# A change to a kernel

A Trainium2 kernel in Tile. Each change is traced through the code before it is run; then its result is given, and at the end why.

## The inputs

From the reference program:

~~~python
D_MODEL = 1024
BATCH = 1
SEQ = 512
DEPTH = 1
DEC_BATCH = 1
DEC_SEQ = 256
PAST_LEN = 128
N_META = 16
NORM_EPS = 1e-6
SSM_WIDTH = D_MODEL // 2
SSM_GROUP = 16
SSM_GROUPS = SSM_WIDTH // SSM_GROUP
SSM_STATE = 64
SSM_DT_MIN = 1e-3
SSM_DT_MAX = 1e-1
RET_HEADS = 4
RET_QK_DIM = 128
RET_V_DIM = 2 * RET_QK_DIM
RET_QK_WIDTH = RET_HEADS * RET_QK_DIM
RET_V_WIDTH = RET_HEADS * RET_V_DIM
RET_CHUNK = 128
ROPE_BASE = 10000.0
D_FF = ((-(-8 * D_MODEL // 3) + 255) // 256) * 256
IN_SPLITS = (SSM_WIDTH, RET_QK_WIDTH, RET_QK_WIDTH, RET_V_WIDTH, RET_V_WIDTH, D_MODEL, D_MODEL)
IN_WIDTH = sum(IN_SPLITS)
IN_SPLIT_POINTS = tuple(sum(IN_SPLITS[:i + 1]) for i in range(len(IN_SPLITS) - 1))
kernel_name = "hybrid_s5_retention_encoder"
_drawn_inputs = setup_inputs
def setup_inputs(seed: int = 0) -> dict:
    key = jax.random.key(seed)
    ks = jax.random.split(key, 24)
    f32 = jnp.float32
    def normal(k, shape):
        return jax.random.normal(k, shape, f32)
    def dense(k, fan_in, fan_out):
        return normal(k, (DEPTH, fan_in, fan_out)) * fan_in ** -0.5
    def gain(k, shape):
        return 1.0 + 0.02 * normal(k, shape)
    ssm_shape = (DEPTH, 2, SSM_GROUPS, SSM_STATE)
    b_shape = (DEPTH, 2, SSM_GROUPS, SSM_STATE, SSM_GROUP)
    c_shape = (DEPTH, 2, SSM_GROUPS, SSM_GROUP, SSM_STATE)
    n_idx = jnp.arange(SSM_STATE, dtype=f32)
    heads = jnp.arange(RET_HEADS, dtype=f32)
    decay_init = jnp.log(2.0 ** (5.0 + heads) - 1.0)
    return {
        "x_prompt": normal(ks[0], (BATCH, SEQ, D_MODEL)),
        "x_sample": normal(ks[1], (DEC_BATCH, DEC_SEQ, D_MODEL)),
        "meta_tokens": 0.5 * normal(ks[2], (N_META, D_MODEL)),
        "norm_mix_g": gain(ks[3], (DEPTH, D_MODEL)),
        "w_in": dense(ks[4], D_MODEL, IN_WIDTH),
        "ssm_lam_re": -0.5 + 0.01 * normal(ks[5], ssm_shape),
        "ssm_lam_im": jnp.pi * n_idx + 0.01 * normal(ks[6], ssm_shape),
        "ssm_log_step": jax.random.uniform(ks[7], (DEPTH, 2, SSM_GROUPS), f32,
                                           math.log(SSM_DT_MIN), math.log(SSM_DT_MAX)),
        "ssm_b_re": normal(ks[8], b_shape) * (2 * SSM_GROUP) ** -0.5,
        "ssm_b_im": normal(ks[9], b_shape) * (2 * SSM_GROUP) ** -0.5,
        "ssm_c_re": 0.5 * normal(ks[10], c_shape),
        "ssm_c_im": 0.5 * normal(ks[11], c_shape),
        "ssm_d": normal(ks[12], (DEPTH, SSM_WIDTH)),
        "w_ssm_glu": dense(ks[13], SSM_WIDTH, 2 * D_MODEL),
        "ret_decay_logit": decay_init + 0.01 * normal(ks[14], (DEPTH, 2, RET_HEADS)),
        "w_ret_out": dense(ks[15], RET_V_WIDTH, D_MODEL),
        "w_out": dense(ks[16], D_MODEL, D_MODEL),
        "norm_ffn_g": gain(ks[17], (DEPTH, D_MODEL)),
        "w_ffn_in": dense(ks[18], D_MODEL, 2 * D_FF),
        "w_ffn_out": dense(ks[19], D_FF, D_MODEL),
        "norm_final_g": gain(ks[20], (D_MODEL,)),
    }
def setup_inputs(seed=0):
    import zlib
    import numpy as np
    out = dict(_drawn_inputs(seed))
    spreads = {}
    factors = {'norm_mix_g': 3.965, 'ssm_lam_re': 8.0, 'norm_ffn_g': 4.087, 'norm_final_g': 2.958}
    for name, (base, spread) in spreads.items():
        noise = np.random.default_rng([zlib.crc32(name.encode()), seed]).standard_normal(out[name].shape)
        drawn = base * np.exp(spread * noise) if base else spread * noise
        out[name] = jnp.asarray(drawn.astype(out[name].dtype))
    for name, factor in factors.items():
        out[name] = (out[name] * factor).astype(out[name].dtype)
    return out
~~~

## The kernel

This version passes the check below. Parts that the changes do not touch are left out, as marked.

~~~python
import math
from collections import deque
import concourse.bass as bass
import concourse.tile as tile
from concourse import mybir
from concourse.masks import make_identity
F32 = mybir.dt.float32
F32R = mybir.dt.float32r
I32 = mybir.dt.int32
AF = mybir.ActivationFunctionType
ALU = mybir.AluOpType
PSUM = bass.MemoryType.PSUM
DRAM = bass.MemoryType.DRAM
D = 1024
NM = 16
SP = 512
SS = 256
NT = SP + SS
NA = NT + NM
KT = D // 128
H = 4
DV = 256
G = 32
DFF = 2816
KF = DFF // 128
EPS = 1e-6
MAGIC = 12582912.0
QSCALE = 128 ** -0.5
SPILL = 10
WR = 3
WH = 6
EARLY = (1, 2)
AH = 6
WARM = 24
NPLAIN = 20
NC = 3
PV = ((1, 0, 0, 1), (0, 1, 0, 0), (0, 1, 1, 0), (0, 1, 0, 1))
ZR = (1, 0, 0, 1)
PL = {3: (0, 1, 1, 0), 5: (0, 1, 0, 0), 6: (0, 0, 0, 0)}
PLAN = (2, 1, 1, 1, 1, 1)
VLP = (0, 1, 2)
SEQ = 'KS VM A F Z0 V0 B F KT QD F V1 C F KL V2 D F S2 F VL F ST KU F KR F O2 S1 QL ZL F Z2 F O1 S0 QU F Z1 DL QR F O0 QS F'
HALF = 3.84
E_T = (0, 0.5)
R_T = (12, 0.8)
D_T = (10, 0.6)
X_T = (38, 1.5)
S_T = (8, 6.0)
T_FREE = 72
C_DT = 3.308
Y_T = (72, 3.91)
XB = 4
XG = "VPPPPPP"
DMA = "x0 p x1 x2 g f0 f1 f2 w0 x3 x4 f3 w1 x5 f4 x6 f5 f6 w2 b c"
START = "r0 r1 r2 s11 d0 d1 m0 h0 g1 d2 l0 g2 m1 h1 w0 l1 m2 h2 l2 r3 u0 d3 w1 g3 r4 d4 m3 h3 g4 l3 u1 m4 h4 r5 d5 l4 g5 r6 d6 w2 m5 h5 l5 u2 g6 m6 h6 l6"
def build(nc, tc, I, O):
    V = nc.vector
    A = nc.scalar
    P = nc.gpsimd
    T = nc.tensor
    def pool(name, bufs=1, side=None, space=None):
        kw = {}
        if space is not None:
            kw["space"] = space
        if side is not None:
            kw["side"] = side
        if space is not DRAM:
            kw["reuse_waits"] = "tile"
        return tc.tile_pool(name=name, bufs=bufs, **kw)
    def raw(t):
        return t.bitcast(F32)
    def mm3(out, l, r, start, stop):
        T.matmul(out, l[0], r[0], start=start, stop=False)
        T.matmul(out, l[0], r[1], start=False, stop=False)
        T.matmul(out, l[1], r[0], start=False, stop=stop)
    def mm(out, l, r, start=True, stop=True):
        T.matmul(out, l, r, start=start, stop=stop)
    def tt(e, out, a, b, op):
        e.tensor_tensor(out=out, in0=a, in1=b, op=op)
    def ts(e, out, a, s1, op0, s2=None, op1=None):
        if op1 is None:
            e.tensor_scalar(out=out, in0=a, scalar1=s1, scalar2=None, op0=op0)
        else:
            e.tensor_scalar(out=out, in0=a, scalar1=s1, scalar2=s2, op0=op0, op1=op1)
    def stt(out, a, s, b, op0, op1):
        V.scalar_tensor_tensor(out=out, in0=a, scalar=s, in1=b, op0=op0, op1=op1)
    def act(out, a, f, **kw):
        A.activation(out=out, in_=a, func=f, **kw)
    C3, C4 = P, P
    MUL, ADD, SUB = ALU.mult, ALU.add, ALU.subtract
    ctx = []
    def enter(cm):
        p = cm.__enter__()
        ctx.append(cm)
        return p
    def leave(cm):
        ctx.remove(cm)
        cm.__exit__(None, None, None)
    dr = enter(pool("dr", space=DRAM))
    uscr = dr.tile([512, 8, 99], F32, name="uscr")
    yscr = dr.tile([512, 8, 97], F32, name="yscr")
    kdscr = dr.tile([G, 16, 15, 16], F32, name="kdscr")
    fbscr = dr.tile([G // 4, 128, 2, 4, 128], F32, name="fbscr")
    kqscr = dr.tile([2 * H, 128, NA], F32, name="kqscr")
    vscr = dr.tile([H, 128, 6, DV], F32, name="vscr")
    vmscr = dr.tile([H, NM, DV], F32, name="vmscr")
    zscr = dr.tile([H, 128, 6, DV], F32, name="zscr")
    tabscr = dr.tile([H, 128, 6, 256], F32, name="tabscr")
    gascr = dr.tile([KT, 128, NT], F32, name="gascr")
    gbscr = dr.tile([KT, 128, NT], F32, name="gbscr")
    pp_cm = pool("pp", bufs=2, space=PSUM)
    pp = enter(pp_cm)
    p1_cm = pool("p1", bufs=4, space=PSUM)
    p1 = enter(p1_cm)
    def pair():
        return pp.tile([128, 2, 512], F32, name="pair", tag="pair")
    def single():
        return p1.tile([128, 512], F32, name="single", tag="single")
    cp = enter(pool("cp"))
    ident = cp.tile([128, 128], F32, name="ident")
    make_identity(nc, ident)
    mhalf = cp.tile([128, 8], F32, name="mhalf")
    P.memset(mhalf, -0.5)
    zero8 = cp.tile([128, 8], F32, name="zero8")
    P.memset(zero8, 0.0)
    wk = enter(pool("wk"))
    w4_cm = pool("w4", side="right")
    w4 = enter(w4_cm)
    def load(src, p=None):
        if p is None:
            r = wk.tile([128, 1024], F32, name="wraw", tag="wraw", bufs=WR)
        else:
            r = p.tile([128, 1024], F32, name="wrax", tag="wrax")
        nc.sync.dma_start(out=r, in_=src)
        return r
    def convert(x, eng=V, p=wk, bufs=WH, tag="w"):
        hi = p.tile([128, 512], F32R, name="whi", tag=tag + "hi", bufs=bufs)
        lo = p.tile([128, 512], F32R, name="wlo", tag=tag + "lo", bufs=bufs)
        act(hi, x, AF.Copy)
        tt(eng, lo, x, raw(hi), SUB)
        return hi, lo
    def whole(src, **kw):
        box = []
        def first():
            box.append(load(src))
            return convert(box[0][:, 0:512], **kw)
        return [first, lambda: convert(box[0][:, 512:1024], **kw)]
    class Ops:
        def __init__(self, src, ahead):
            self.src, self.q, self.ahead = src, deque(), ahead
        def fill(self, n):
            while len(self.q) < n:
                f = next(self.src, None)
                if f is None:
                    return
                self.q.append(f())
        def next(self):
            self.fill(1)
            w = self.q.popleft()
            self.fill(self.ahead)
            return w
        def two(self):
            return [self.next(), self.next()]
    srcs = [I["win"][i] for i in range(44)] + [I["wro"][i] for i in range(KT)] + [I["wglu"][i] for i in range(KT)]
    raws = {}
    gp = hp = ha = pb = None
    def fetch(*js):
        for j in js:
            if j < len(srcs) and j not in raws:
                raws[j] = load(srcs[j], w4 if j % 4 == 3 else None)
    def plain(j, eng=V):
        def first():
            fetch(j, j + 1, j + 2)
            return convert(raws[j][:, 0:512], eng)
        return [first, lambda: convert(raws[j][:, 512:1024], eng)]
    def weights():
        for i in range(NPLAIN):
            yield from plain(i, P if i == 3 else V)
        for i in range(12):
            yield from units.pop(i) if i in units else pair_unit(i)
        rq = [ret_unit(44 + 2 * i) for i in range(4)]
        for op in ("p1", "p5", "p2", "p3", "p6", "p7", "p4"):
            yield from (rq[0][op], rq[1][op])
        for u in rq[2:]:
            yield from (u[op] for op in ("p1", "p2", "p5", "p3", "p6", "p7", "p4"))
        for j in range(52, len(srcs)):
            yield from plain(j)
    def ret_unit(j):
        def pieces():
            g, u = raws[j], raws[j + 1]
            return g[:, 0:512], g[:, 512:1024], u[:, 0:512], u[:, 512:1024]
        def p1():
            fetch(j, j + 1)
            a11, a12, a21, a22 = pieces()
            w = convert(a11)
            tt(P, a21, a21, a22, ADD)
            tt(P, a11, a21, a11, SUB)
            return w
        def p2():
            a11, a12, a21, a22 = pieces()
            w = convert(a12)
            tt(P, a12, a12, a11, SUB)
            return w
        def p6():
            a11, a12, a21, a22 = pieces()
            w = convert(a11)
            tt(P, a11, a22, a11, SUB)
            return w
        def p7():
            w = convert(pieces()[0])
            if j != 46:
                fetch(j + 4)
            return w
        def p4():
            w = convert(pieces()[3])
            fetch(j + 5, *((j + 6,) if j == 44 else ()))
            return w
        return {"p1": p1, "p2": p2, "p6": p6, "p7": p7, "p4": p4,
                "p3": lambda: convert(pieces()[1]), "p5": lambda: convert(pieces()[2])}
    def pair_unit(i):
        j = NPLAIN + 2 * i
        def pieces():
            g, u = raws[j], raws[j + 1]
            return g[:, 0:512], g[:, 512:1024], u[:, 0:512], u[:, 512:1024]
        def early():
            a11, a12, a21, a22 = pieces()
            tt(P, a21, a21, a22, ADD)
        early_sums[i] = early
        def p1():
            fetch(j, j + 1, j + 2)
            a11, a12, a21, a22 = pieces()
            w = convert(a11)
            if i == 0:
                early()
            tt(P, a11, a21, a11, SUB)
            return w
        def p2():
            return convert(pieces()[1])
        def p6():
            a11, a12, a21, a22 = pieces()
            w = convert(a11)
            tt(P, a12, a12, a11, SUB)
            return w
        def p3():
            a11, a12, a21, a22 = pieces()
            w = convert(a12)
            tt(P, a11, a22, a11, SUB)
            return w
        def p7():
            w = convert(pieces()[0])
            fetch(j + 4)
            return w
        def p4():
            w = convert(pieces()[3])
            if i < 11:
                if i + 1 not in early_sums:
                    units[i + 1] = pair_unit(i + 1)
                early_sums[i + 1]()
            return w
        def p5():
            w = convert(pieces()[2])
            fetch(j + 5)
            return w
        return [p1, p2, p6, p3, p7, p4, p5]
    early_sums, units = {}, {}
    def wsl(w, off, n):
        return [x[:, off % 512:off % 512 + n] for x in w[off // 512]]
    def rstd_of(ss, width, p, n=1, parts=128):
        r = p.tile([128, n], F32, name="rstd", tag="rstd", bufs=4)
        v = p.tile([128, n], F32, name="rvar", tag="rvar", bufs=4)
        y = p.tile([128, n], F32, name="rtmp", tag="rtmp", bufs=4)
# ... lines 272 to 282 left out
    def rstd_from(part, ss, p, n=1):
        r, v, y = (p.tile([128, n], F32, name=m, tag=f"{m}{n}", bufs=3) for m in ("rstd", "rvar", "rtmp"))
# ... lines 285 to 298 left out
    n1 = [n1p.tile([128, KT, NA], F32R, name=f"n1{s}") for s in ("hi", "lo")]
    sp_cm = pool("sp", side="right")
    sp = enter(sp_cm)
    lgc = cp.tile([128, 8], F32, name="lgc")
    dcols = cp.tile([128, 6, 4], F32, name="dcols")
    carry = cp.tile([128, 4], F32, name="carry")
    wm = cp.tile([16, 4], F32, name="wm")
    prm = sp.tile([128, 3, G], F32, name="prm")
    Bb = sp.tile([128, 2, G, 16], F32, name="Bb")
    Cc = sp.tile([128, 2, G, 16], F32, name="Cc")
    pwE = sp.tile([128, 2, 8, G], F32, name="pwE")
    pwF = sp.tile([128, 2, 9, G], F32, name="pwF")
    A8 = cp.tile([128, 2, 2, G], F32, name="A8")
    Dg = sp.tile([48, 16, G], F32, name="Dg")
    dcol = sp.tile([48, G], F32, name="dcol")
    eye = sp.tile([48, 16], F32, name="eye")
    nb = [0]
    tp = []
    def tmp(n=G, dt=F32):
        nb[0] += 1
        return tp[-1].tile([128, n], dt, name=f"pt{nb[0]}", tag="pt", bufs=44 if tp[-1] is x0 else 12)
# ... lines 320 to 341 left out
    def together(*gens):
        gens = list(gens)
        while gens:
            for g in list(gens):
                if next(g, gens) is gens:
                    gens.remove(g)
                else:
                    yield
    def chain(*ops):
        for f in ops:
            f()
            yield
    pw = sp.tile([128, 2, 9, G], F32, name="pw")
    def s5_params():
# ... lines 356 to 364 left out
        def magnitude():
            tt(V, mag, lr, dt, MUL)
            yield
            yield from pexp(mag, G)
# ... lines 369 to 383 left out
            def sine():
                ts(V, sn, zz, 1.0 / 362880, MUL)
                yield
                for c in (-1.0 / 5040, 1.0 / 120, -1.0 / 6):
                    stt(sn, sn, c, zz, ADD, MUL)
                    yield
                stt(sn, sn, 1.0, r, ADD, MUL)
                yield
            def cosine():
                ts(V, cs, zz, -1.0 / 3628800, MUL)
                yield
                for c in (1.0 / 40320, -1.0 / 720, 1.0 / 24, -0.5):
                    stt(cs, cs, c, zz, ADD, MUL)
                    yield
                ts(V, cs, cs, 1.0, ADD)
                yield
# ... lines 400 to 408 left out
        def denominator():
            yield from chain(
                lambda: tt(V, den, lr, lr, MUL),
                lambda: tt(V, dn, li, li, MUL),
                lambda: tt(V, den, den, dn, ADD),
                lambda: V.reciprocal(out=den, in_=den))
# ... lines 415 to 420 left out
        def powers():
            for st, n in ((1, 1), (2, 2), (4, 4)):
                ts_ = [x0.tile([128, 4, G], F32, name="pq", tag="pq", bufs=4)[:, :n] for _ in range(4)]
# ... lines 424 to 433 left out
        bts = [x0.tile([128, G, 16], F32, name="bt", tag="bt", bufs=2) for _ in range(2)]
# ... lines 435 to 465 left out
    def late_params():
        for ri in range(2):
            V.tensor_copy(out=A8[:, 0, ri, :], in_=pw[:, 0, 8, :])
            ts(V, A8[:, 1, ri, :], pw[:, 1, 8, :], 1.0 if ri == 0 else -1.0, MUL)
            V.tensor_copy(out=pwF[0:64, ri, 1:9], in_=pw[0:64, ri, 1:9, :])
            V.tensor_copy(out=pwF[64:128, ri, 1:9], in_=pw[64:128, ri, 8:0:-1, :])
        ts(P, Cc[:, 1], Cc[:, 1], -1.0, MUL)
        tt(P, Dg[32:48], eye[32:48, :, None].to_broadcast([16, 16, G]),
           dcol[32:48, None, :].to_broadcast([16, 16, G]), MUL)
# ... lines 475 to 477 left out
    braw = x0.tile([128, 2, G, 16], F32, name="braw")
    gmix = x0.tile([128, KT, 1], F32, name="gmix")
    rows = [128] * 6 + [NM]
    xts, xfs = {}, {}
    ones = x0.tile([128, 128], F32, name="ones")
    P.memset(ones, 1.0)
    def load_x(i):
        src = I["meta"]
        if i < 6:
            src = I["xp"][128 * i:128 * i + 128] if i < 4 else I["xs"][128 * (i - 4):128 * (i - 4) + 128]
        xts[i] = x0.tile([128, D], F32, name="xt", tag="xt", bufs=XB)
        nc.sync.dma_start(out=xts[i][:rows[i]], in_=src)
    def load_f(i):
        n = rows[i]
        xfs[i] = x0.tile([128, KT, 128], F32, name="xf", tag="xf", bufs=7)[:, :, :n]
        nc.sync.dma_start(out=xfs[i], in_=I["xT"][i] if i < 6 else I["mT"])
# ... lines 494 to 516 left out
    def row_scale(i):
        n = rows[i]
        ss = x0.tile([128, 1], F32, name="ss", tag="ss", bufs=4)
        act(xts[i][:n], xts[i][:n], AF.Square, accum_out=ss[:n])
        rs[i] = rstd_of(ss[:n], D, x0, 1, n)
    def spread_scale(i):
        n = rows[i]
        dg = x0.tile([128, 128], F32, name="dg", tag="dg", bufs=2)
        ts(V, dg[:n, :n], ident[:n, :n], rs[i][:, 0:1], MUL)
        rbs[i] = single()
        mm(rbs[i][:, :n], ones[:n, :], dg[:n, :n])
    def gain(i):
        n = rows[i]
        if XG[i] == "P":
            tt(P, xfs[i], xfs[i], gmix.to_broadcast([128, KT, n]), MUL)
        elif XG[i] == "A":
            for k in range(KT):
                act(xfs[i][:, k], xfs[i][:, k], AF.Copy, scale=gmix[:, k])
    def scale_row(i):
        n = rows[i]
        rb = rbs[i][:, None, :n]
        if XG[i] == "V":
            for k in range(KT):
                stt(xfs[i][:, k], xfs[i][:, k], gmix[:, k], rbs[i][:, :n], MUL, MUL)
        else:
            tt(V, xfs[i], xfs[i], rb.to_broadcast([128, KT, n]), MUL)
    def n1_part(i):
        return [x[:, :, 128 * i:128 * i + rows[i]] for x in n1]
    def n1_hi(i):
        act(n1_part(i)[0], xfs[i], AF.Copy)
    def n1_lo(i):
        hi, lo = n1_part(i)
        tt(V, lo, xfs[i], raw(hi), SUB)
    def proj_block(ps, w, c0, width, kt=KT, act_src=n1, wofs=0, by_pass=False):
        if by_pass:
            for n, (i, j) in enumerate(((0, 0), (1, 0), (0, 1))):
                for k in range(kt):
                    mm(ps[:, :width], wsl(w, wofs + k * 128, 128)[i], act_src[j][:, k, c0:c0 + width],
                       n == 0 and k == 0, n == 2 and k == kt - 1)
            return
        for k in range(kt):
            mm3(ps[:, :width], wsl(w, wofs + k * 128, 128), [x[:, k, c0:c0 + width] for x in act_src],
                k == 0, k == kt - 1)
    def banks(ps):
        return [ps[:, 0], ps[:, 1]]
    def proj_fm(ps, w, meta=0, **kw):
        for b in range(2):
            proj_block(ps[:, b], w, 384 * b, 384 + meta * b, **kw)
    ups, uws = {}, {}
    def u_block(m, b):
        if b == 0:
            ups[m] = [single(), single()] if m == 2 else banks(pair())
        proj_block(ups[m][b], uws[m], 384 * b, 384 + NM * b, by_pass=m == 0 and b == 0)
    def u_out(m):
        us = s5.tile([128, 8, 99], F32, name="us", tag="us", bufs=2)
        act(us[:, :, 66:67], zero8[:, :, None], AF.Copy)
        for blk, lo_, hi_, t0 in ((0, 0, 384, 2), (1, 0, 128, 50), (1, 128, 384, 67), (1, 384, 400, 0)):
            act(us[:, :, t0:t0 + (hi_ - lo_) // 8],
                ups[m][blk][:, lo_:hi_].rearrange("p (c t) -> p t c", t=8), AF.Copy)
        nc.sync.dma_start(out=uscr[128 * m:128 * m + 128], in_=us)
        if m % 2:
            uv = uscr[128 * (m - 1):128 * m + 128].rearrange("(g h) t c -> t h g c", h=16)
            for t in range(8):
                nc.sync.dma_start(out=Vt[16 * t:16 * t + 16, 8 * m - 8:8 * m + 8, :], in_=uv[t])
    params = s5_params()
    def step(n):
        for _ in range(n):
            next(params, None)
    calls = {"r": row_scale, "g": gain, "d": spread_scale, "m": scale_row, "h": n1_hi, "l": n1_lo,
             "s": step, "u": lambda m: u_block(m, 0), "w": lambda m: uws.update({m: ws.two()})}
    for d in START.split():
        calls[d[0]](int(d[1:]))
    u_block(0, 1)
# ... lines 590 to 596 left out
    Vt = s5.tile([128, G, 99], F32, name="Vt")
    X = s5.tile([128, 2, G, 99], F32, name="X")
    BK = 4
    NB = G // BK
    def gbank(b, pwt, t0, Bm, neg):
        gs = slice(b * BK, (b + 1) * BK)
        er9 = s5t.tile([128, BK, 9, 16], F32, name="er", tag="er", bufs=2)
        ei9 = s5t.tile([128, BK, 9, 16], F32, name="ei", tag="ei", bufs=2)
# ... lines 605 to 613 left out
        tm = s5.tile([128, BK, 8, 16], F32, name="tm", tag="tm", bufs=1)
        tn = s5t.tile([128, BK, 8, 16], F32, name="tn", tag="tn", bufs=1)
# ... lines 616 to 623 left out
    def e_lane():
        def transposed(e):
            et = s5.tile([128, 2, BK, 128], F32, name="et", tag="et", bufs=2)
            for ri in range(2):
                ps = single()
                for g in range(BK):
                    T.transpose(ps[:, g * 128:(g + 1) * 128],
                                e[ri][:, g, 1:9].rearrange("p t h -> p (t h)"), ident)
                act(et[:, ri].rearrange("p g c -> p (g c)"), ps, AF.Copy)
            return et
# ... lines 634 to 641 left out
        for b in range(NB):
# ... lines 643 to 647 left out
            et = ets.pop(b)
            for g2 in range(BK // 2):
                ps = single()
                psv = ps[:, :396].rearrange("p (g r c) -> p r g c", g=2, r=2)
                for gg in range(2):
                    g = g2 * 2 + gg
                    for ri in range(2):
                        mm(psv[:, ri, gg], et[:, ri, g, :], Vt[:, b * BK + g, :])
                gs = slice(b * BK + g2 * 2, b * BK + g2 * 2 + 2)
                act(X[0:64, :, gs, :], psv[0:64], AF.Copy)
                act(X[64:128, :, gs, 2:66], psv[64:128, :, :, 65:1:-1], AF.Copy)
# ... lines 659 to 662 left out
    def scan_lane():
        Xf = X.rearrange("p r g c -> p (r g) c")
        A8f = A8.rearrange("p k r g -> p k (r g)")
        def step(dst, src, nseq, parts):
            pr = s5.tile([128, 2, 2, 64], F32, name="prod", tag="prod", bufs=1)
            pv = pr[:parts, :nseq]
            sh = [parts, nseq, 2, 64]
            def seqs(s0):
                a = Xf[:parts, :, s0:s0 + 65 * (nseq - 1) + 1:65] if nseq > 1 else Xf[:parts, :, s0:s0 + 1]
                return a.rearrange("p x s -> p s x")
# ... lines 673 to 687 left out
    def table_lane():
        bms = [s5t.tile([128, 2, BK, 48], F32, name=f"bm{i}") for i in range(2)]
# ... lines 690 to 692 left out
        for b in range(NB + 2):
# ... lines 694 to 711 left out
            if 0 < b < NB + 1:
# ... lines 713 to 715 left out
                ks = s5t.tile([48, BK, 9, 16], F32, name="ks", tag="ks", bufs=2)
                for g2 in range(BK // 2):
                    ps = single()
                    psv = ps[:48, :288].rearrange("p (g c) -> p g c", g=2)
                    for gg in range(2):
                        g = g2 * 2 + gg
                        for ri in range(2):
                            mm(psv[:, gg], bm[:, ri, g, :],
                               f[ri][:, g].rearrange("p t h -> p (t h)"), ri == 0, ri == 1)
                    act(ks[:, g2 * 2:g2 * 2 + 2].rearrange("p g j h -> p g (j h)"), psv, AF.Copy)
                kss[b - 1] = ks
            yield
    GK = 2 * math.sqrt(2 / math.pi)
    def y_lane():
        def tables(b):
            while tabled[0] <= b:
                next(lanes["s"])
        def load_t(b2):
            tables(2 * b2 + 1)
            tg = s5.tile([128, 2 * BK, 128], F32, name="tg", tag="tg", bufs=2)
            kv = kdscr[8 * b2:8 * b2 + 8].rearrange("g h l k -> h g (l k)")
            for t in range(8):
                nc.sync.dma_start(out=tg[16 * t:16 * t + 16], in_=kv[:, :, 16 * (7 - t):16 * (15 - t)])
            return tg
        def load_f(b):
            tables(b)
            fb = s5.tile([128, 2, BK, 128], F32, name="fb", tag="et", bufs=2)
            nc.sync.dma_start(out=fb, in_=fbscr[b])
            return fb
        def carried(b):
            gs = slice(b * BK, (b + 1) * BK)
            sy = s5.tile([128, 2, BK, 97], F32, name="sy", tag="us", bufs=2)
            act(sy[0:64], X[0:64, :, gs, 1:98], AF.Copy)
            act(sy[64:128, :, :, 0:64], X[64:128, :, gs, 64:0:-1], AF.Copy)
            V.memset(sy[64:128, :, :, 64:65], 0.0)
            V.tensor_copy(out=sy[64:128, :, :, 65:97], in_=X[64:128, :, gs, 97:65:-1])
            return sy
# ... lines 753 to 760 left out
        for b in range(NB + 1):
# ... lines 762 to 776 left out
            if b > 0:
                c = b - 1
                psv = pss.pop(c)
                if c % 2 == 0:
                    yss[c // 2] = s5.tile([128, 2 * BK, 97], F32, name="ys", tag="ys", bufs=2)
                ys = yss[c // 2]
                t1 = s5.tile([128, BK, 97], F32, name="gt1", tag="tm", bufs=1)
# ... lines 784 to 826 left out
    def ret_tables():
        def rt(tag):
            return s5.tile([128, 2, 256], F32, name="rt", tag=tag, bufs=2)
        for h in range(H):
            def dc(j):
                return dcols[:, j, h:h + 1]
# ... lines 833 to 852 left out
    KH = [slice(0, 4), slice(4, 8)]
    TH = [slice(0, 384), slice(384, 768)]
    def quarter(r, c):
        return [x[:, KH[r], TH[c]] for x in n1]
    B11, B21, T1, T2, B22, T3, T4 = range(7)
    nops = {B11: quarter(0, 0), B21: quarter(1, 0), B22: quarter(1, 1), T1: quarter(0, 1)}
    def rsum(out, op, c, eng):
        hi, lo = (raw(x[:, c]) for x in nops[op])
        tt(eng, out, hi, lo, ADD)
    def n1_split(op, c, x, eng=V):
        hi, lo = nops[op]
        act(hi[:, c], x, AF.Copy)
        tt(eng, lo[:, c], x, raw(hi[:, c]), SUB)
    def sums_lane():
        for c in range(4):
            x, y = (tc_.tile([128, 384], F32, name=n, tag=n) for n in ("sx", "sy"))
# ... lines 869 to 882 left out
    dlg = s5.tile([128, 8], F32, name="dlg")
    midx = s5.tile([16, 1], F32, name="midx")
    rel = s5.tile([128, 2, 256], F32, name="rel")
    jrow = s5.tile([128, 256], F32, name="jrow")
# ... lines 887 to 889 left out
    def spread(name, t0, dt, n):
        return [(t0 + dt * i, name) for i in range(n)]
# ... lines 892 to 894 left out
    def passed(t):
        clock[0] += t
        while events and events[0][0] <= clock[0] + 0.01:
            run_event(events.popleft()[1])
    cms = {}
    def run_event(name):
        nonlocal tn1, tc_
        if name == "free":
# ... lines 903 to 909 left out
            for op in (T4, T3, T2):
                nops[op] = [tn1.tile([128, 4, 384], F32R, name=f"n1t{op}{x}") for x in ("hi", "lo")]
# ... lines 912 to 917 left out
    def bank():
        return pb.tile([128, 512], F32, name="bank", tag="bank")
    def small(name, bufs=1):
        return gp.tile([128, 384], F32, name=name, tag=name, bufs=bufs)
    def product(op, ops, kt=4):
        w = ws.next()
        ps = bank()[:, :384]
        for k in range(kt):
            mm3(ps, [x[:, k * 128:(k + 1) * 128] for x in w], [x[:, k, :] for x in ops[op]], k == 0, k == kt - 1)
        return ps
    def gate_pair(i, done):
        def prod(op):
            return product(op, nops)
        q1, u1, u2 = small("q1"), small("u1"), small("u2")
        act(q1, prod(B11), AF.Copy)
        yield
# ... lines 934 to 936 left out
        yield
        tt(V, u1, prod(T2), q1, ADD)
        yield
        c12 = small("c", NC)
        tt(V, c12, prod(B22), u1, ADD)
        yield
        tt(V, u2, prod(T3), u1, ADD)
        yield
        c21 = small("c", NC)
        tt(V, c21, prod(T4), u2, ADD)
        done(i, 1, 0, c21)
        yield
# ... lines 949 to 951 left out
        done(i, 0, 1, c12)
        tt(V, c22, p5, u2, ADD)
        done(i, 1, 1, c22)
        yield
    def gate_done(i, r, c, x):
        act(x, x, AF.Sigmoid)
        nc.sync.dma_start(out=(gbscr if r else gascr)[i][:, TH[c]], in_=x)
    def gate_pairs():
        for i in range(KT):
            yield from gate_pair(i, gate_done)
    st = [dict() for _ in range(H)]
    def hilo(name, shape, src, eng=V, p=None):
        p = p or hp
        hi = p.tile(shape, F32R, name=name + "hi", tag=name + "hi")
        lo = p.tile(shape, F32R, name=name + "lo", tag=name + "lo")
        act(hi, src, AF.Copy)
        tt(eng, lo, src, raw(hi), SUB)
        return hi, lo
    def tab(h, name, j, bufs=1, p=None):
        t = (p or hp).tile([128, 2, 256], F32, name=name, tag=name, bufs=bufs)
        nc.sync.dma_start(out=t, in_=tabscr[h][:, 2 * j:2 * j + 2])
        return t
    def rotated(i, n):
        x = (hp if i % 2 else ha).tile([128, NA], F32, name="kr", tag="qr" if i % 2 else "kr", bufs=1 + i % 2)
        s = ha.tile([128, NA], F32, name="sw", tag="sw", bufs=1)
        nc.sync.dma_start(out=x[:, :n], in_=kqscr[i][:, :n])
        nc.sync.dma_start(out=s[0:64, :n], in_=kqscr[i][64:128, :n])
        nc.sync.dma_start(out=s[64:128, :n], in_=kqscr[i][0:64, :n])
        return x[:, :n], s[:, :n]
    def turn(x, s):
        for a, z, c in ((0, SP, 0), (SP, NT, 0), (NT, x.shape[1], SP)):
            if z > a:
                tt(P, s[:, a:z], s[:, a:z], tabs[1][:, c:c + z - a], MUL)
                tt(V, x[:, a:z], x[:, a:z], tabs[0][:, c:c + z - a], MUL)
    def k_load(h):
        if h < H:
            st[h]["kr"], st[h]["ks"] = rotated(2 * h, NA)
            st[h]["kw"] = tab(h, "wk", 2, p=ha)
    def k_turn(h):
        if h < H:
            turn(st[h]["kr"], st[h]["ks"])
    def k_rope(h):
        if h < H:
            kr = st[h]["kr"]
            tt(V, kr, kr, st[h]["ks"], ADD)
            kwT = st[h]["kw"].rearrange("p a b -> p (a b)")
            tt(P, kwT, kr[:, 0:SP], kwT, MUL)
            st[h]["kwT"] = kwT
    def k_split(h):
        st[h]["k"] = hilo("kT", [128, NT], st[h]["kr"][:, :NT])
    def q_load(h):
        if h < H:
            st[h]["qr"], st[h]["qs"] = rotated(2 * h + 1, NT)
            st[h]["wq"] = tab(h, "wq", 1, 2)
    def dm_load(h):
        if h < H:
            st[h]["dm"] = tab(h, "dm", 0)
    def q_turn(h):
        if h < H:
            turn(st[h]["qr"], st[h]["qs"])
    def q_rope(h):
        if h < H:
            tt(V, st[h]["qr"], st[h]["qr"], st[h]["qs"], ADD)
    def q_split(h):
        if h < H:
            st[h]["q"] = hilo("qT", [128, NT], st[h]["qr"])
    def q_decay(h):
        qr, wq = st[h]["qr"], st[h]["wq"]
        tt(P, wq[:, 1], qr[:, 0:256], wq[:, 1], MUL)
        qf = qr.rearrange("p (n c) -> p n c", n=3)
        tt(P, qf, qf, wq[:, 0:1].to_broadcast([128, 3, 256]), MUL)
        st[h]["qf"], st[h]["qb"] = qf, wq[:, 1]
    VP = (2, 0, 1)
    def vr():
        return ha.tile([128, 2, DV], F32, name="vr", tag="vr", bufs=2)
    def vm_load(h):
        if h < H:
            st[h]["vmr"] = vr()[:NM, 0]
            nc.sync.dma_start(out=st[h]["vmr"], in_=vmscr[h])
    def v_load(h, i):
        if h < H:
            st[h]["vr", i] = vr()
            nc.sync.dma_start(out=st[h]["vr", i], in_=vscr[h][:, 2 * VP[i]:2 * VP[i] + 2])
    def vm_split(h):
        st[h]["vm"] = hilo("vm", [16, DV], st[h]["vmr"], p=ha)
        v_load(h, 1)
    def v_split(h, i):
        if i == 0:
            st[h]["v"] = [hp.tile([128, 6, DV], F32R, name=n, tag=n) for n in ("vhi", "vlo")]
        j = 2 * VP[i]
        vhi, vlo = (x[:, j:j + 2] for x in st[h]["v"])
        act(vhi, st[h]["vr", i], AF.Copy)
        tt(P if i in VLP else V, vlo, st[h]["vr", i], raw(vhi), SUB)
        if i == 0:
            v_load(h, 2)
    def k_states(h):
        kr, kwT = st[h]["kr"], st[h]["kwT"]
        ps = bank()
        for j in range(4):
            T.transpose(ps[:, j * 128:(j + 1) * 128], kwT[:, j * 128:(j + 1) * 128], ident)
        kw = hilo("kw", [128, 512], ps, p=ha)
        ps = bank()
        T.transpose(ps[:16, :128], kr[:, NT:], ident)
        kmw = ha.tile([16, 128], F32, name="kmw", tag="kmw")
        ts(V, kmw, ps[:16, :128], wm[:, h:h + 1], MUL)
        st[h]["kw"] = kw
        st[h]["km"] = hilo("km", [16, 128], kmw, p=ha)
    def states(h):
        vhi, vlo = st[h]["v"]
        kw = st[h]["kw"]
        S0 = hp.tile([128, DV], F32, name="S0", tag="S0")
        S1 = hp.tile([128, DV], F32, name="S1", tag="S1")
        Sb = hp.tile([128, DV], F32, name="Sb", tag="Sb")
# ... lines 1065 to 1075 left out
    def scores(h, ch):
        khl, qhl, dm = st[h]["k"], st[h]["q"], st[h]["dm"]
        ps = bank()
        for s_ in range(2):
            k0 = 256 * ch + 128 * s_
            mm3(ps[:, s_ * 256:(s_ + 1) * 256], [x[:, k0:k0 + 128] for x in khl],
                [x[:, 256 * ch:256 * ch + 256] for x in qhl], True, True)
        sr = hp.tile([128, 512], F32, name="sr", tag="sr", bufs=1)
        tt(V, sr, ps, dm.rearrange("p a b -> p (a b)"), MUL)
        st[h]["s", ch] = hilo("sT", [128, 512], sr)
    def outs(h, ch):
# ... lines 1087 to 1100 left out
        ss = hp.tile([128, 2], F32, name="ssr", tag="ssr", bufs=3)
        zo = hp.tile([128, 2, DV], F32, name="zo", tag="zo", bufs=1)
# ... lines 1103 to 1105 left out
    def z_out(h, ch):
        zo, po, r = st[h]["z", ch]
        for ct in range(2):
            ts(V, zo[:, ct], po[:, ct * 256:(ct + 1) * 256], r[:, ct:ct + 1], MUL)
        nc.sync.dma_start(out=zscr[h][:, 2 * ch:2 * ch + 2], in_=zo)
    filler = gate_pairs()
    def f(n=1):
        for _ in range(n):
            next(filler, None)
    t1s = {}
    def t1_sum(c, eng):
        x = small(("q1", "u1", "u2")[c]) if c < 3 else hp.tile([128, 512], F32, name="sr", tag="sr", bufs=1)[:, :384]
        b1 = hp.tile([128, 2, DV], F32, name="zo", tag="zo", bufs=1).rearrange("p a b -> p (a b)")[:, :384]
        rsum(x, T1, c, eng)
        rsum(b1, B11, c, eng)
        tt(eng, x, x, b1, SUB)
        t1s[c] = x
    def b_start():
# ... lines 1124 to 1136 left out
        tabs.extend(ha.tile([128, SP + NM], F32, name=n) for n in ("cosT", "sinT"))
# ... lines 1138 to 1164 left out
    def stage():
        return s5.tile([128, NA], F32, name="sgst", tag="sgst", bufs=2)
# ... lines 1167 to 1224 left out
    def plain_units():
        for i in range(2 * H):
            yield from kq_unit(i)
        for h in range(H - 1):
            yield from v_unit(h)
# ... lines 1230 to 1256 left out
    def z_load(h):
        if h < H:
            z = g2.tile([128, 6, DV], F32, name="z", tag="z", bufs=2)
            nc.sync.dma_start(out=z, in_=zscr[h])
            zs[h] = z
    zs = {}
    g2 = None
    def z_start():
        nonlocal g2
        leave(cms["ha"])
        cms["g2"] = pool("g2", side="right")
        g2 = enter(cms["g2"])
        z_load(0)
        z_load(1)
    def t1_split(h, c):
        if h == 0:
            n1_split(T1, c, t1s[c])
# ... lines 1274 to 1294 left out
    def operand(p, op):
        return [p.tile([128, 4, 384], F32R, name=f"z{op}{x}") for x in ("hi", "lo")]
# ... lines 1297 to 1318 left out
    def z_split(op, k, x, eng=V):
        hi, lo = (t[:, k] for t in zops[op])
        act(hi, x, AF.Copy)
        tt(eng, lo, x, raw(hi), SUB)
    todo = []
    def g_done(h, r, c, x):
        s = g2.tile([128, 384], F32, name="gs", tag="gs", bufs=4)
        act(s, x, AF.Sigmoid)
        tt(P, s, x, s, MUL)
        todo.append(z_features(h, r, c, s))
    def forward():
        for t in list(todo):
            if next(t, todo) is todo:
                todo.remove(t)
    zr_cm = pool("zr")
    zrp = enter(zr_cm)
    zr = [zrp.tile([128, 384], F32, name=f"zr{i}") for i in range(4)]
# ... lines 1336 to 1345 left out
    while todo:
        forward()
    leave(cms["g2"])
    leave(cms["gp"])
    leave(cms["tn"])
# ... lines 1351 to 1356 left out
    yT = [glp.tile([128, 4, NT], F32R, name=f"yT{x}") for x in ("hi", "lo")]
    def slot(name="sgb"):
        return glp.tile([128, 2, 384], F32, name=name, tag="sgb", bufs=8)
    def small(name):
        return glp.tile([128, 384], F32, name=name, tag=name, bufs=2)
    zy = [t[:, c] for t in (slot("zy"), slot("zy")) for c in range(2)]
    def z_less(dst, src, op, part, sign, es):
        for c in range(4):
            t = raw(zops[op][part][:, c])
            if sign < 0:
                tt(es[c], dst[c], t, src[c], SUB)
            else:
                tt(es[c], dst[c], src[c], t, ADD if sign else SUB)
    def z_splits(op, src):
        for c in range(4):
            z_split(op, c, src[c], P if PL[op][c] else V)
    sgbs = []
    def sgb_load(m):
        t = slot()
        nc.sync.dma_start(out=t, in_=gbscr[m].rearrange("p (b c) -> p b c", b=2))
        sgbs.append(t)
    def gated(m, c, x):
        tt(P, sgbs[m][:, c], x, sgbs[m][:, c], MUL)
# ... lines 1380 to 1408 left out
    def y_load(m):
        yr = glp.tile([128, 8, 97], F32, name="yr", tag="yr", bufs=2)
        nc.sync.dma_start(out=yr, in_=yscr[128 * m:128 * m + 128])
        return yr
    def y_split(m, yr):
        for lo_, hi_, c0 in ((0, SP, 0), (SP, NT, 65)):
            n = (hi_ - lo_) // 8
            oh = yT[0][:, m, lo_:hi_].rearrange("p (c t) -> p t c", t=8)
            ol = yT[1][:, m, lo_:hi_].rearrange("p (c t) -> p t c", t=8)
            act(oh, yr[:, :, c0:c0 + n], AF.Copy)
            tt(V, ol, yr[:, :, c0:c0 + n], raw(oh), SUB)
# ... lines 1420 to 1456 left out
    mx2 = [mxps[0].tile([128, KT, 384], F32R, name=f"mx2{s}") for s in ("hi", "lo")]
    mx1 = [mxps[1].tile([128, KT, 384], F32R, name=f"mx1{s}") for s in ("hi", "lo")]
    def glu_block(w, wofs):
        ps = [bank()[:, :384] for _ in range(2)]
        for b in range(2):
            proj_block(ps[b], w, 384 * b, 384, kt=4, act_src=yT, wofs=wofs)
        return ps
    for m in range(KT):
        sga = glp.tile([128, 2, 384], F32, name="sga", tag="yr", bufs=2)
# ... lines 1466 to 1481 left out
    hres = hp2.tile([128, 6, D], F32, name="hres")
    gffn = hp2.tile([128, D], F32, name="gffn")
# ... lines 1484 to 1490 left out
    n2 = [[n2pa.tile([128, 4, 384], F32R, name=f"n2{op}{s}") for s in ("hi", "lo")] for op in range(2)]
    boxes = {}
    def fetch2(m):
        if m < KF and m not in boxes:
            boxes[m] = load(I["wfi"][2 * m]), load(I["wfi"][2 * m + 1], fp if m % 2 else None)
    def ffn_early(m):
        box = []
        def p1():
            box.append(load(I["wfi"][2 * m]))
            return convert(box[0][:, 0:512])
        return [p1, lambda: convert(box[0][:, 512:1024])]
    def ffn_unit(m):
        def pieces():
            g, u = boxes[m]
            return g[:, 0:512], g[:, 512:1024], u[:, 0:512], u[:, 512:1024]
        def s1():
            a11, a12, a21, a22 = pieces()
            tt(P, a21, a21, a22, ADD)
        def s2():
            a11, a12, a21, a22 = pieces()
            tt(P, a11, a21, a11, SUB)
        def p1():
            fetch2(m)
            w = convert(pieces()[0])
            s1()
            return w
        def p2():
            s2()
            return convert(pieces()[1])
        def p5():
            if m in EARLY:
                s1()
                s2()
            a11, a12, a21, a22 = pieces()
            w = convert(a21)
            tt(P, a12, a12, a11, SUB)
            if m:
                fetch2(m + 1)
            return w
        def p6():
            a11, a12, a21, a22 = pieces()
            w = convert(a11)
            tt(P, a11, a22, a11, SUB)
            return w
        def p4():
            w = convert(pieces()[3])
            fetch2(m + 1)
            fetch2(m + 2)
            return w
        return ([p5] if m in EARLY else [p1, p2, p5]) + [
            p6, lambda: convert(pieces()[1]), lambda: convert(pieces()[0]), p4]
    def weights_b():
        for kp in range(4):
            yield from whole(I["wo"][0, kp])
        for kp in range(2):
            yield from whole(I["wo"][1, kp])
        for kp in range(2, 4):
            yield from whole(I["wo"][1, kp], p=we, bufs=4, tag="e")
        for m in EARLY:
            yield from ffn_early(m)
        for m in range(KF):
            yield from ffn_unit(m)
    ws = Ops(weights_b(), WH - 2)
    accs = [bank() for _ in range(6)]
    def mx_tile(i, k):
        return [x[:, k, 128 * (i % 3):128 * (i % 3) + 128] for x in (mx1 if i < 3 else mx2)]
# ... lines 1557 to 1565 left out
    def at(op, j):
        cs = slice(j * 128, j * 128 + 128)
        return n2[op][0][:, :, cs], n2[op][1][:, :, cs]
    def rows_transposed(nx):
        ps = []
        for hf in range(2):
            p = bank()
            for q in range(4):
                k = hf * 4 + q
                T.transpose(p[:, q * 128:(q + 1) * 128], nx[:, k * 128:(k + 1) * 128], ident)
            ps.append(p.rearrange("p (q c) -> p q c", q=4))
        return ps
    def rows_first(ps, j, mid):
        b1 = wx.tile([128, 4, 128], F32, name="b1", tag="b1", bufs=3)
        for op in (B11, B21):
            hi, lo = at(op, j)
            act(hi, ps[op], AF.Copy)
            tt(V, lo, ps[op], raw(hi), SUB)
        act(b1, ps[0], AF.Copy)
        keep[j] = b1
        mid()
    def rows_second(ps, j, nx, mid):
# ... lines 1588 to 1592 left out
        x3, x4 = (wx.tile([128, 4, 128], F32, name="xc", tag="xc", bufs=2) for _ in range(2))
        def low(e, op, x):
            tt(e, lo[op], x, raw(hi[op]), SUB)
# ... lines 1596 to 1613 left out
    def none():
        pass
    def col_half(i):
        ps = bank()
        for k in range(KT):
            mm3(ps, mx_tile(i, k), wos[k], k == 0, k == KT - 1)
        return ps
    def row_stats(i):
        nx = wx.tile([128, D], F32, name="nx2", tag="nx2", bufs=2)
        ss = wx.tile([128, 1], F32, name="ss", tag="ss", bufs=4)
        act(nx, hres[:, i], AF.Square, accum_out=ss)
        return nx, rstd_of(ss, D, wx)
    def add_half(i, ps):
        hs = hres[:, i, 512:1024]
        tt(V, hs, ps, hs, ADD)
    def scale_rows(i, nx, r):
        stt(nx, hres[:, i], r[:, 0:1], gffn, MUL, MUL)
# ... lines 1631 to 1633 left out
    for i in range(6):
        if i == 3:
# ... lines 1636 to 1638 left out
            n2 += [[n2pb.tile([128, 4, 384], F32R, name=f"n2{op}{s}") for s in ("hi", "lo")]
# ... lines 1640 to 1670 left out
    def small(name, bufs=1):
        return f1.tile([128, 384], F32, name=name, tag=name, bufs=bufs)
# ... lines 1673 to 1679 left out
    def h11(i):
        return hres[:, i, 0:512]
    def h12(i):
        return hres[:, i, 512:1024]
    def h21(i):
        return hres[:, 3 + i, 0:512]
    def h22(i):
        return hres[:, 3 + i, 512:1024]
    ffs = []
    ffscr = dr.tile([SPILL, 128, NT], F32, name="ffscr")
    def prod(op):
        return product(op, n2)
    def gated(m, get, fr):
# ... lines 1693 to 1701 left out
        yield
        q5, u2, c12 = (small(n) for n in ("q5", "u2", "c12"))
        act(q5, get(T1), AF.Copy)
        tt(V, u2, get(T2), q1, ADD)
        tt(P, c12, u2, q5, ADD)
        yield
        tt(V, c12, get(B22), c12, ADD)
        act(sB, c12, AF.Sigmoid)
        tt(P, sB, c12, sB, MUL)
        yield
        tt(V, u2, get(T3), u2, ADD)
        tt(P, q5, u2, q5, ADD)
        tt(P, fr[:, 384:], q5, sB, MUL)
        yield
        tt(V, u2, get(T4), u2, ADD)
        tt(V, fr[:, 0:384], u2, sA, MUL)
    for m in range(KF):
        fr = fp.tile([128, NT], F32, name="fr", tag="fr", bufs=KF - SPILL)
# ... lines 1720 to 1734 left out
    def ahl():
        return [f2r.tile([128, 384], F32R, name=n, tag=n, bufs=AH) for n in ("ahi", "alo")]
    def fback():
        return f2r.tile([128, NT], F32, name="fback", tag="fback", bufs=SPILL)
    def w21():
        return f2r.tile([128, 1024], F32, name="w21", tag="w21", bufs=6)
# ... lines 1741 to 1743 left out
    def aconv(x, eng):
        hi, lo = ahl()
        act(hi, x, AF.Copy)
        tt(eng, lo, x, raw(hi), SUB)
        return hi, lo
# ... lines 1749 to 1751 left out
    class Pair:
        def __init__(self, p, j, last):
            self.p, self.j, self.last = p, j, last
            self.w = [self.load(0)]
            self.f = []
        def load(self, hf):
            src = I["wfo"][hf, self.p]
            if self.last == (hf == 0):
                t = w21()
            elif self.j < WR:
                return load(src)
            else:
                t = f2r.tile([128, 1024], F32, name="w20", tag="w20", bufs=3)
            nc.sync.dma_start(out=t, in_=src)
            return t
        def rest(self):
            self.w.append(self.load(1))
            for m in (2 * self.p, 2 * self.p + 1):
                if ffs[m] is None:
                    t = fback()
                    nc.sync.dma_start(out=t, in_=ffscr[m])
                    self.f.append(t)
                else:
                    self.f.append(ffs[m])
# ... lines 1776 to 1802 left out
    def f2src():
        for g in groups:
            prs = [Pair(p, j, g is groups[-1]) for j, p in enumerate(g)]
            if g is groups[-1]:
                for p in prs:
                    p.rest()
            for op in range(7):
                for p in prs:
                    if len(p.w) == 1:
                        p.rest()
                    yield lambda p=p, op=op: p.operands(op)
# ... lines 1814 to 1821 left out
    fss = f2.tile([128, 12], F32, name="fss")
    def rows_out(i, q, yo):
        dst = O["yp"][128 * i:128 * i + 128] if i < 4 else O["ys"][128 * (i - 4):128 * (i - 4) + 128]
        nc.sync.dma_start(out=dst[:, 512 * q:512 * q + 512], in_=yo)
    def row_tile():
        return f2.tile([128, 512], F32, name="yq", tag="yq", bufs=7)
    def finish(i, r, spare=False):
        for q in range(2):
            yo = row_tile()
            cs = slice(512 * q, 512 * q + 512)
            if spare:
                act(yo, hres[:, i, cs], AF.Copy, scale=r[:, 0:1])
                tt(P, yo, yo, gfin[:, cs], MUL)
            else:
                stt(yo, hres[:, i, cs], r[:, 0:1], gfin[:, cs], MUL, MUL)
            rows_out(i, q, yo)
    def square(h, s):
        yo = f2.tile([128, 512], F32, name="yo", tag="yo", bufs=1)
        act(yo, h, AF.Square, accum_out=s)
    def first_half(i, h):
        square(h, fss[:, i:i + 1])
        ts(P, fss[:, i:i + 1], fss[:, i:i + 1], 1.0 / D, MUL, EPS, ADD)
    def second_half(i, h):
        s2 = fss[:, 6 + i:7 + i]
        square(h, s2)
        return rstd_from(fss[:, i:i + 1], s2, f2)
    uses = {P1: (h11, h12, h21, h22), P2: (h11,), P5: (h12, h22), P6: (h12, h21, h22),
            P3: (h12,), P7: (h22, h21), P4: (h21,)}
    def accumulate(op, i, ps):
        return [lambda h=h: tt(V, h(i), ps, h(i), ADD) for h in uses[op]]
    def products(accs, w, g, k):
        for i in range(3):
            mm3(accs[i], [x[:, 128 * i:128 * i + 128] for x in w[0]], w[1], k == 0, k == len(g) - 1)
# ... lines 1855 to 1904 left out
def layout(x):
    import numpy as np
    def c(a):
        return np.ascontiguousarray(a, dtype=np.float32)
    w = np.asarray(x["w_in"])[0]
    def fm(w2):
        k, n = w2.shape
        return w2.reshape(k // 128, 128, n // 128, 128).transpose(2, 1, 0, 3).reshape(n // 128, 128, k)
    def tm(w2):
        k, n = w2.shape
        return w2.reshape(2, 4, 128, n // 256, 256).transpose(3, 0, 2, 1, 4).reshape(n // 256, 2, 128, 1024)
    u, q, k, v, g, ga, gb = np.split(w, np.cumsum((512, 512, 512, 1024, 1024, 1024)), axis=1)
    fq, fk, tv, fga, fgb = fm(q), fm(k), tm(v), fm(ga), fm(gb)
# ... lines 1918 to 1931 left out
    def dp(a):
        return np.asarray(a)[0].transpose((0, 2, 1) + tuple(range(3, np.asarray(a).ndim - 1))).reshape(
            (128, G) + np.asarray(a).shape[4:])
# ... lines 1935 to 1937 left out
    def cc(a):
        return np.asarray(a)[0].transpose(0, 3, 1, 2).reshape(128, G, 16)
# ... lines 1940 to 1977 left out
def kernel(**inputs):
# ... lines 1979 to 1982 left out
    ins = {k: nc.dram_tensor(f"in_{k}", a.shape, F32, kind="ExternalInput").ap() for k, a in arrays.items()}
    outs = {
        "yp": nc.dram_tensor("out_yp", (SP, D), F32, kind="ExternalOutput").ap(),
        "ys": nc.dram_tensor("out_ys", (SS, D), F32, kind="ExternalOutput").ap(),
# ... lines 1987 to 1992 left out
~~~

## The check

Each version is built for the chip and then run in the instruction-level simulator with its race detector on. The run must end, and the outputs must be finite and agree with the reference within bounds. A version can fail by a data race, a semaphore race, a deadlock, NaN or inf, wrong values, a read of memory that it has not written, or a refusal by the build. The simulator fills memory that was never written with NaN and refuses most reads of bytes that still belong to an earlier tile. Tile gives a tile its slot at its first write; tiles of one tag take their slots in the order in which the code first writes them, while other ready work may be reordered; a deadlock over slots is found when the kernel is built.

## Change 1, to the kernel above

~~~diff
--- before.py
+++ after.py
@@ -52,7 +52,7 @@
 XB = 4
 XG = "VPPPPPP"
 DMA = "x0 p x1 x2 g f0 f1 f2 w0 x3 x4 f3 w1 x5 f4 x6 f5 f6 w2 b c"
-START = "r0 r1 r2 s11 d0 d1 m0 h0 g1 d2 l0 g2 m1 h1 w0 l1 m2 h2 l2 r3 u0 d3 w1 g3 r4 d4 m3 h3 g4 l3 u1 m4 h4 r5 d5 l4 g5 r6 d6 w2 m5 h5 l5 u2 g6 m6 h6 l6"
+START = "r0 r1 r2 s11 d0 d1 m0 h0 g1 d2 g2 m1 h1 w0 l0 m2 h2 l1 u0 l2 r3 r4 d3 d4 g3 g4 m3 h3 w1 l3 m4 u1 h4 r5 d5 l4 g5 r6 d6 w2 m5 h5 l5 u2 g6 m6 h6 l6"
 def build(nc, tc, I, O):
     V = nc.vector
     A = nc.scalar
~~~

### Trace

1. The diff has one hunk, the `START` string; only call order changes.
 - `l0` moves from after `d2` to after `w0`; `l1` now follows `h2`. This touches `n1[1]` columns 0:128 and 128:256.
 - `u0` moves ahead of `l2` and `r3` (it was `l2 r3 u0`). This touches a `pair` PSUM slot and `n1` columns 0:384.
 - `r4`, `d4` and `g4` move ahead of `m3`. This touches tags `xt`, `ss`, `rstd`, `dg` and `single`, and `xfs[4]`.
 - `w1` moves to after `h3`, and `u1` to between `m4` and `h4`. This touches the weight queue tags and the second `pair` slot.

2. Dispatch. `for d in START.split(): calls[d[0]](int(d[1:]))` runs the entries in string order. The token multiset is unchanged: one each of r, d, m, h and l for 0..6, g for 1..6, u and w for 0..2, and one `s11`. Nothing is dropped or doubled.

3. Are the moved `l0` and `l1` sound? `n1_lo(i)` runs `tt(V, lo, xfs[i], raw(hi), SUB)`. It needs `xfs[i]` scaled by `m` and `hi` written by `h`. The order has `m0 h0` before `l0` and `m1 h1` before `l1`. Tag `xf` has `bufs=7` for seven tiles, so `xfs[0]` and `xfs[1]` stay held. Both are closed by those lines.

4. Tiles 3 and 4 drawn together. `r3 r4` make the fourth and fifth `ss` and `rstd` tiles with 4 slots. The fifth reuses the slot of `r0`, whose `rs[0]` was last read by `d0`, already issued. `dg` has two slots: `d3` and `d4` take them after the matmuls of `d1` and `d2` are issued. `single` has four banks: d0, d1, d2, d3, then `d4` takes the bank of d0, whose reader `m0` comes earlier. `d5` reuses d1 after `m1`, and `d6` reuses d2 after `m2`. `u2` asks for two singles and gets the banks of d3 and d4, whose readers `m3` and `m4` come first. No slot cycle appears in these counts. The insides of `rstd_of` are partly left out.

5. `g3 g4` precede `m3` and `m4`. `XG[3]` and `XG[4]` are "P", so the gain is applied on GpSimd in SBUF and then `scale_row` reads PSUM on VectorE. The operands are legal and the order holds.

6. Weights. `w0`, `w1` and `w2` still occur in that order, so `ws.two()` still hands out the same halves. `w0` precedes `u0`, and `w1` precedes `u1`. Pairs: `u0` and `u1` take the two `pair` slots as before.

7. What does `u0` read? `u_block(0, 0)` calls `proj_block(ups[m][b], uws[m], 384 * b, 384 + NM * b, by_pass=m == 0 and b == 0)`, so c0 = 0, width = 384, kt = 8. With `by_pass` the passes are (0,0), (1,0), (0,1), and each multiplies `act_src[j][:, k, c0:c0 + width]`.
 - Pass 0, k=0: `n1[0][:, 0, 0:384]`. Writers are `h0`, `h1` and `h2`, all earlier.
 - Pass 1, k=4: the high part again, columns 0:384, written.
 - Pass 2, k=0 through k=7: `n1[1][:, k, 0:384]`, the low part.

8. Who has written those low columns before `u0`? `n1_part(i)` gives columns `128 * i:128 * i + rows[i]`. `l0` wrote 0:128 and `l1` wrote 128:256. Columns 256:384 belong to `l2`. The new order reads `... w0 l0 m2 h2 l1 u0 l2 ...`, so `l2` is issued after `u0`.

9. Might the scheduler turn the two round? Dependencies are taken from access order: `u0` reads before `l2` writes, which makes `l2` wait on `u0` (write after read). The matmul has no earlier writer of 256:384 to wait for. The by-pass order only delays the low reads to the end of the same block; it creates no dependency on `l2`. The printed code has no other writer of `n1[1]` before this point: only `n1_lo` writes it, and `n1_split` belongs to later operands.

10. Effect: pass 2 reads 128 columns in each of 8 k blocks of `n1lo` that were never written, on every schedule. The simulator holds NaN there, or another tile's leftover bytes if the region was used earlier. The product goes into `ups[0]` bank 0, columns 256:384, then through `act(us[...])` into `uscr`, so it matters to the result.

11. Remaining: `u1` sits before `h4` but reads only columns 0:384, all complete once `l2` is issued before it. `u_block(0, 1)` runs after the whole string, with `l3`..`l6` done. `u2` also reads 0:384, already complete. These close.

12. Weighing: the slot, bank and weight-order changes close by count. The one fault is certain: the `u0` matmuls are expected to read `n1lo` columns 256:384 before `l2` has written them. The ordering itself is a tracked write after read, so no race is expected first. The forecast is a read of unwritten memory; NaN in the results would be its consequence.

Verdict before the run: it reads memory that it has not written, or goes out of bounds (chance of passing: 3 in 100).

### Result

The version read memory that it had not written, or went out of bounds.

~~~text
RuntimeError: Attempt to read data for sbuf tensor n1lo_96 (id: 10) accessed memory that's partially uninitialized
~~~

## Trying a fix

Steps 7 to 10 found this fault: the message's `n1lo_96` is the tile `n1lo`, and "partially uninitialized" fits columns 256:384 alone being unwritten when `u0` reads 0:384. A repair has to issue `l2` before `u0`; exchanging these two neighbours does so and keeps every other move.

~~~diff
--- before.py
+++ after.py
@@ -53,5 +53,5 @@
 XG = "VPPPPPP"
 DMA = "x0 p x1 x2 g f0 f1 f2 w0 x3 x4 f3 w1 x5 f4 x6 f5 f6 w2 b c"
-START = "r0 r1 r2 s11 d0 d1 m0 h0 g1 d2 g2 m1 h1 w0 l0 m2 h2 l1 u0 l2 r3 r4 d3 d4 g3 g4 m3 h3 w1 l3 m4 u1 h4 r5 d5 l4 g5 r6 d6 w2 m5 h5 l5 u2 g6 m6 h6 l6"
+START = "r0 r1 r2 s11 d0 d1 m0 h0 g1 d2 g2 m1 h1 w0 l0 m2 h2 l1 l2 u0 r3 r4 d3 d4 g3 g4 m3 h3 w1 l3 m4 u1 h4 r5 d5 l4 g5 r6 d6 w2 m5 h5 l5 u2 g6 m6 h6 l6"
 def build(nc, tc, I, O):
     V = nc.vector
~~~

With `l0`, `l1` and `l2` all before `u0`, the low part is written over columns 0:384 and the matmuls wait for those writes. `u1` and `u2` read the same columns later. No tile or buffer is added. The remaining risk is a slot cycle from drawing rows 3 and 4 together, in `xt` with its four buffers or in the left-out part of `rstd_of`; the counts in the trace make that unlikely. Chance of passing: 93 in 100.

The patched version passed the check.

The run confirms that issuing `l2` before `u0` cures the fault: the low-half reads now have all their writers ahead of them. It gives up only the move of `u0` past `l2`; `u0` still precedes `r3`. The forecast rests `xt` on "the counts in the trace", but step 4 counts `ss`, `rstd`, `dg` and `single`, not `xt`. The other moves were tested only together, and the patched version was not run on a chip.

## Why change 1 failed

A read must have its writer earlier in the order of the code, because Tile takes dependencies from the order of accesses; a later write can only be ordered behind the read. In the version before the change, `l2 r3 u0` gave that protection.

A chip would be harmed as well (not run): the matmul would multiply whatever bytes lie in that SBUF region, and `u_out` carries the sums to `uscr`.

The trace in hindsight. Steps 7 to 9 decided it. Step 1 is false in "`r4`, `d4` and `g4` move ahead of `m3`": the old string already had `r4 d4 m3 h3 g4`, so only `g4` crossed `m3`; `r4` moved ahead of `d3`, and `d4` ahead of `g3`. The finding does not rest on it. The build reached simulation, so step 4's doubt about slots, which rested partly on the left-out body of `rstd_of`, met no build deadlock, and the patched version passed with those moves kept. The checker refused the read itself before any NaN was reported. No second fault showed.

To carry over. When a read moves earlier in the code, or a write moves later, list the range that each operand reads and check that the writers of all of it, low parts included, come earlier in the code; a pass that uses the low half last does not make a later-issued writer come first.
